# A change to a kernel

A Trainium2 kernel in raw Bass. Each change is traced through the code before it is run; then its result is given, and at the end why.

## The inputs

From the reference program:

~~~python
D_MODEL = 1024
BATCH = 1
SEQ = 256
DEPTH = 2
GRID_W = 64
CTX_LEN = 256
HEAD_DIM = 64
A_Q_HEADS = 8
A_KV_HEADS = 2
B_HEADS = 4
B_KEY_DIM = 128
B_VAL_DIM = 128
HGRN_CHUNK = 32
C_HEADS = 16
NA_ROWS = 8
NA_COLS = 16
D_FF = 2816
CONV_W = 3
ROPE_THETA = 10000.0
Q_BLOCK = 128
EPS = 1e-6
ATTN_SCALE = HEAD_DIM ** -0.5
HGRN_SCALE = B_KEY_DIM ** -0.5
N_EVEN = (DEPTH + 1) // 2
N_ODD = DEPTH // 2
A_Q_W = A_Q_HEADS * HEAD_DIM
A_KV_W = A_KV_HEADS * HEAD_DIM
B_K_W = B_HEADS * B_KEY_DIM
B_V_W = B_HEADS * B_VAL_DIM
EVEN_IN_W = A_Q_W + 2 * A_KV_W + 3 * B_K_W + 2 * B_V_W
EVEN_SPLITS = (A_Q_W, A_Q_W + A_KV_W, A_Q_W + 2 * A_KV_W, A_Q_W + 2 * A_KV_W + B_K_W,
               A_Q_W + 2 * A_KV_W + 2 * B_K_W, A_Q_W + 2 * A_KV_W + 3 * B_K_W,
               A_Q_W + 2 * A_KV_W + 3 * B_K_W + B_V_W)
EVEN_OUT_W = A_Q_W + B_V_W
C_W = C_HEADS * HEAD_DIM
MOBA_HEAD_DIM = 128
MOBA_HEADS = D_MODEL // (2 * MOBA_HEAD_DIM)
MOBA_BLOCK = 256
MOBA_TOPK = 3
GLA_DV = 128
def setup_inputs(seed=0):
    out = dict(first_inputs(seed))
    for name, value in second_inputs(seed + 1).items():
        if name != "x":
            out[name + "_2"] = value
    return out
def setup_inputs(seed=0):
    import zlib
    import numpy as np
    out = dict(_drawn_inputs(seed))
    spreads = {}
    factors = {'even_q_norm': 3.833,
     'even_k_norm': 3.525,
     'odd_rpb': 4.573,
     'ffn_conv_b': 2.834,
     'rpe_bias_2': 3.447,
     'ev_gk_b_2': 8.0,
     'ev_norm_2': 27.238,
     'od_a_log_2': 3.941,
     'od_norm_2': 31.352}
    for name, (base, spread) in spreads.items():
        noise = np.random.default_rng([zlib.crc32(name.encode()), seed]).standard_normal(out[name].shape)
        drawn = base * np.exp(spread * noise) if base else spread * noise
        out[name] = __import__('jax').numpy.asarray(drawn.astype(out[name].dtype))
    for name, factor in factors.items():
        out[name] = (out[name] * factor).astype(out[name].dtype)
    return out
~~~

## The kernel

This version passes the check below. Parts that the changes do not touch are left out, as marked.

~~~python
from contextlib import ExitStack
import numpy as np
import concourse.bass as bass
from concourse import mybir
F32 = mybir.dt.float32
ALU = mybir.AluOpType
ACT = mybir.ActivationFunctionType
AX = mybir.AxisListType.X
# ... lines 9 to 15 stand in the diff
COLS = {}
_n = 0
# ... lines 18 to 30 left out
class Queues:
    def __init__(self, nc, ctx):
        self.nc, self.ctx = nc, ctx
        self.q = {e: [] for e in "pvags"}
        self.sem = {e: ctx.enter_context(nc.semaphore("done_" + e)) for e in "pvag"}
# ... lines 36 to 41 stand in the diff
        return name
    def wait(self, e, toks):
        for t in toks:
            if t is None:
                continue
            if isinstance(t, list):
                self.wait(e, t)
                continue
            s, v = t
            if v == 0:
                continue
            if self.seen[e].get(s, 0) >= v:
                continue
            self.seen[e][s] = v
            self.q[e].append(lambda eng, s=self.sem[s], v=v: eng.wait_ge(s, v))
    def op(self, e, f, *w):
        self.wait(e, w)
# ... lines 59 to 68 stand in the diff
        self.n[sem] += 16
        self.q[e].append(lambda eng, s=self.sem[sem]: eng.dma_start(out, in_).then_inc(s, 16))
# ... lines 71 to 76 stand in the diff
        op, quiet = Q.op, Q.quiet
        def sb(name, shape):
            return ctx.enter_context(nc.sbuf_tensor(name, shape, F32))
        ring = sb("ring", [128, RING, SLOT])
        X = sb("X", [128, 4, 1024])
        HT = sb("HT", [128, 8, 512])
        arena = sb("arena", [128, ARENA])
        ident = sb("ident", [128, 128])
        ones = sb("ones", [128, 128])
# ... lines 86 to 91 stand in the diff
        free = [None] * 8
        bank_at = [0]
# ... lines 94 to 97 left out
        Q.new_sem("small")
        Q.new_sem("outs")
        top = [0]
        def carve(*shape):
            n = int(np.prod(shape))
            a = top[0]
            top[0] += n
            assert top[0] <= ARENA, top[0]
            v = arena[:, a:a + n]
            if len(shape) == 2:
                return v.rearrange("p (a b) -> p a b", b=shape[1])
            if len(shape) == 3:
                return v.rearrange("p (a b c) -> p a b c", b=shape[1], c=shape[2])
            return v
        st_top = [0]
        def cstat(n):
            a = st_top[0]
            st_top[0] += n
# ... lines 116 to 122 stand in the diff
            st_top[0] = 0
            for i in range(8):
                free[i] = None
        def load(dst, src, *w):
            return Q.dma("g", "small", dst, src, *w)
        jobs = [0]
        released = {}
        def weights(*parts):
# ... lines 131 to 137 stand in the diff
                tok = Q.dma("s", f"w{s}", dst(ring[:, s, :]), src)
            return i, ring[:, s, :], tok
# ... lines 140 to 143 left out
        def release(i):
            released[i] = Q.now("p")
        def bank(banks=range(8)):
            banks = list(banks)
            b = banks[bank_at[0] % len(banks)]
            bank_at[0] += 1
            return b
        def mm(o, l, r, start, stop, *w):
            quiet("p", lambda e: e.matmul(o, l, r, start=start, stop=stop), *w)
        def mmi(o, l, r, start, stop, *w):
            return op("p", lambda e: e.matmul(o, l, r, start=start, stop=stop), *w)
        def tr(o, i, *w):
            k = i.shape[0]
            return op("p", lambda e: e.transpose(o, i, ident[0:k, 0:k]), *w)
        def vtt(o, a, b, f, *w, e="v"):
            return op(e, lambda g: g.tensor_tensor(o, a, b, f), *w)
        def vts(o, a, s1, s2, f1, f2, *w, e="v"):
            if f2 is None:
                return op(e, lambda g: g.tensor_scalar(o, a, s1, None, f1), *w)
            return op(e, lambda g: g.tensor_scalar(o, a, s1, s2, f1, f2), *w)
        def stt(o, a, s, b, f1, f2, *w):
            return op("v", lambda g: g.scalar_tensor_tensor(out=o, in0=a, scalar=s, in1=b, op0=f1, op1=f2), *w)
        def red(o, a, f, *w):
            return op("v", lambda g: g.tensor_reduce(o, a, AX, f), *w)
        def recip(o, a, *w):
            return op("v", lambda g: g.reciprocal(o, a), *w)
        def vcopy(o, a, *w, e="v"):
            return op(e, lambda g: g.tensor_copy(o, a), *w)
        def act(o, a, f, *w, scale=1.0, bias=0.0, accum=None):
            if accum is None:
                return op("a", lambda g: g.activation(o, a, f, scale=scale, bias=bias), *w)
            return op("a", lambda g: g.activation(o, a, f, scale=scale, bias=bias, accum_out=accum), *w)
        def copy(e, o, a, *w):
            if e == "a":
                return act(o, a, ACT.Copy, *w)
            return vcopy(o, a, *w, e=e)
        def bc(ap, n, at):
            shape = list(ap.shape)
            return ap.unsqueeze(at).broadcast_to(shape[:at] + [n] + shape[at:])
        def col(name, i, n):
            return colp[:, COLS[name] + i:COLS[name] + i + n]
        def row(name, n, i=0):
            return rowp[:, ROWS[name] + i:ROWS[name] + i + n]
# ... lines 187 to 195 left out
        load(X[:, 0:2, :], xv)
        tI = load(X[:, 2:4, :], cv)
# ... lines 198 to 204 stand in the diff
            for j in range(12):
                i, wt, tw = wtile(src[:, 512 * j:512 * j + 512], 8, 512)
                for m in range(4):
                    o = bk[:, (j * 4 + m) * 2:(j * 4 + m) * 2 + 2]
                    for k in range(8):
                        f = mmi if k == 7 else mm
# ... lines 211 to 217 stand in the diff
            t = vtt(dg, bc(ident[:, :], 8, 1), bc(c, 128, 2), MUL, *w)
# ... lines 219 to 225 left out
        def transposed(tiles, norm, sc, sh):
# ... lines 227 to 234 left out
            for i, t in enumerate(tiles):
# ... lines 236 to 240 left out
                for h in range(2):
# ... lines 242 to 246 left out
                    for c in range(4):
                        k = 4 * h + c
                        o, a = HT[:, k, 128 * t:128 * t + 128], ps[b][:, 128 * c:128 * c + 128]
                        if h == 0:
                            z = vts(o, a, sc(t)[:, k:k + 1], sh(t)[:, k:k + 1], MUL, ADD, tt_)
                        else:
# ... lines 253 to 259 stand in the diff
                for k in range(kc):
                    f = mmi if k == kc - 1 else mm
                    tm = f(ps[b][:, 0:n], lhs(k, t), wt[:, k, c0:c0 + n], k == 0, k == kc - 1, tw, free[b])
                free[b] = evac(t, ps[b][:, 0:n], tm)
        def lin_col(wt, tw, c0, m, rhs, kc, ntok, evac, banks=range(8)):
# ... lines 265 to 272 left out
            def f(t, p, tok):
                flip[0] ^= 1
                return copy("va"[flip[0]], dst(t), p, tok)
            return f
        def evc(dst):
            def f(p, tok):
                flip[0] ^= 1
                return copy("va"[flip[0]], dst, p, tok)
            return f
        def attention(items, scale, nbuf=4):
            P = carve(nbuf, 512)
# ... lines 284 to 287 left out
            S = {}
# ... lines 289 to 355 left out
        def even_mixer():
            W, WO = A["even_w_in"][0], A["even_w_out"][0]
            G_ = carve(4, 512)
# ... lines 359 to 362 left out
            AA = carve(4, 768)
# ... lines 364 to 380 left out
            for dst, c in ((Z[0], 1280), (Z[1], 1792), (V, 2304), (G_, 2816)):
                i, wt, tw = wtile(W[:, c:c + 512], 8, 512)
                if dst is G_:
                    lin_tok(wt, tw, 0, 512, ht_tok, 8, range(4), lambda t, p, tok: act(G_[:, t, :], p, ACT.Silu, tok))
# ... lines 385 to 391 stand in the diff
            cs = carve(2, 64)
# ... lines 393 to 412 left out
            for t in range(4):
                b = bank()
                for h in range(4):
                    t_ = tr(ps[b][:, 128 * h:128 * h + 128], AA[:, t, 128 * h:128 * h + 128], Q.now("v"), free[b])
                free[b] = copy("v", QT[:, :, 128 * t:128 * t + 128], ps[b][:, :].rearrange("p (h c) -> p h c", c=128), t_)
# ... lines 418 to 424 stand in the diff
                B0 = 64 * kv
                for grp in range(2):
                    k0 = 0 if grp == 0 else 256
                    t0 = 2 * grp
                    items.append(dict(
                        q=lambda qt, B0=B0, pr=pr, t0=t0: QT[B0:B0 + 64, pr, 128 * (t0 + qt):128 * (t0 + qt) + 128],
                        k=KT[B0:B0 + 64, k0:512], nk=512 - k0, bias=None,
                        v=lambda kt, k0=k0, kv=kv: AA[:, k0 // 128 + kt, 640 + 64 * kv:704 + 64 * kv],
# ... lines 433 to 439 stand in the diff
            O = carve(4, 512)
# ... lines 441 to 444 left out
            S = carve(512)
# ... lines 446 to 448 left out
            for d in range(2):
# ... lines 450 to 470 left out
                for n, c in enumerate(order):
# ... lines 472 to 524 left out
                    if n < 3:
                        tkl = Q.now("p")
                    if d == 0:
# ... lines 528 to 534 stand in the diff
                tq = heads_rstd(O[:, t, :], 4, 128, 1.0 / 128, EPS, SQ[:, t, :], ss[:, 4 * t:4 * t + 4])
# ... lines 536 to 538 left out
                tq = vtt(O[:, t, :], O[:, t, :], G_[:, t, :], MUL, tq)
                b = bank()
# ... lines 541 to 547 stand in the diff
        def project_out(WO, OT, tiles):
            Y = Yh[0] = carve(4, 1024)
            for h in range(2):
                i, wt, tw = wtile(WO[:, 512 * h:512 * h + 512], 8, 512)
# ... lines 552 to 558 stand in the diff
            DG = carve(8, 128)
            SQ = carve(1024)
# ... lines 561 to 566 left out
            for t in tiles:
                act(SQ, Y[:, t, :], ACT.Square, Q.now("a"), accum=ss[:, t:t + 1])
            tq = rstd_of(ss[:, 0:len(tiles)], len(tiles), 1.0 / 1024, EPS, Q.now("a"))
# ... lines 570 to 576 stand in the diff
            WU, WD = A["ffn_w_up"][l], A["ffn_w_down"][l]
            HID = carve(22, NT)
            CB = carve(4, NT)
            cbf = [None] * 4
            for j in range(11):
# ... lines 582 to 588 left out
                for s in range(2):
# ... lines 590 to 606 left out
                    t = act(CB[:, rg, :], CB[:, rg, :], ACT.Silu, done[1])
# ... lines 608 to 614 stand in the diff
                bs = [4 * h + t for t in tiles]
                for q in range(3):
                    kc = (8, 8, 6)[q]
                    i, wt, tw = wtile(WD[1024 * q:1024 * q + 128 * kc, 512 * h:512 * h + 512], kc, 512)
                    for t in tiles:
                        for k in range(kc):
                            f = mmi if k == kc - 1 else mm
                            tm = f(ps[bs[t]][:, :], HID[:, 8 * q + k, 128 * t:128 * t + 128], wt[:, k, :],
                                   q == 0 and k == 0, q == 2 and k == kc - 1, tw)
# ... lines 624 to 630 stand in the diff
            W, WO = A["odd_w_qkv"][0], A["odd_w_out"][0]
# ... lines 632 to 640 left out
            for j in range(2):
# ... lines 642 to 644 left out
                release(i)
            for j in range(2):
# ... lines 647 to 659 stand in the diff
            gone = {}
            got = {}
# ... lines 662 to 676 left out
        def residual_ln(j, gname, bname, l):
# ... lines 678 to 684 left out
            for t in range(2):
# ... lines 686 to 689 left out
                a = vts(X[:, t, :], X[:, t, :], sm[:, 2 + t:3 + t], None, SUB, None, a)
                a = act(Y[:, t, :], X[:, t, :], ACT.Square, a, accum=ss[:, t:t + 1])
# ... lines 692 to 698 stand in the diff
            VM, GV, GG = carve(2, 512), carve(2, 512), carve(2, 512)
# ... lines 700 to 703 left out
            G = carve(2, 256)
# ... lines 705 to 724 left out
            lin_tok(wt, tw, 0, 512, ht_tok, 8, range(2), lambda t, p, tok: act(GG[:, t, :], p, ACT.Silu, tok))
            release(i)
# ... lines 727 to 733 stand in the diff
                tm = mmi(ps[b][:, 0:256], LR[0:16, 128 * t:128 * t + 128], W2[0:16, :], True, True, tw2)
                vtt(G[:, t, :], ps[b][:, 0:256], row("gkb", 256), ADD, tm)
            L_ = carve(2, 256)
            fl = lambda a: a.rearrange("p a b -> p (a b)")
            t = act(fl(L_), fl(G), ACT.Abs, Q.now("v"))
            t = act(fl(L_), fl(L_), ACT.Exp, t, scale=-1.0)
# ... lines 740 to 746 stand in the diff
            S = carve(2, 128)
            O = carve(2, 512)
# ... lines 749 to 800 left out
            readout(O, 4, GG, "evn", OT, 4, range(2))
            BI = carve(4, 512)
# ... lines 803 to 809 stand in the diff
            ss = cstat(nh * 2)
            SQ = carve(nh * 128)
            for t in tiles:
# ... lines 813 to 817 left out
                for q in range(nh // 4):
                    b = bank()
                    for h in range(4):
                        x0 = 512 * q + 128 * h
# ... lines 822 to 828 stand in the diff
            QC, KC, VC = QKV
            GATE = carve(2, 1024)
# ... lines 831 to 848 left out
            for j in range(2):
                i, wt, tw = wtile(W[:, 3072 + 512 * j:3584 + 512 * j], 8, 512)
                lin_tok(wt, tw, 0, 512, ht_tok, 8, range(2),
                        lambda t, p, tok, j=j: act(GATE[:, t, 512 * j:512 * j + 512], p, ACT.Silu, tok))
                release(i)
# ... lines 854 to 860 stand in the diff
            fl = lambda a: a.rearrange("p a b -> p (a b)")
# ... lines 862 to 885 left out
            SQ, RN = carve(512), carve(512)
            for D in (QC, KC):
                for j in range(4):
# ... lines 889 to 891 left out
                    tm = mmi(ps[b][:, :], ones[:, :], SQ, True, True, t)
                    t = vts(RN, ps[b][:, :], EPS, None, ADD, None, tm)
# ... lines 894 to 900 stand in the diff
                        b = bank()
# ... lines 902 to 908 stand in the diff
            E, T, U, W1, B_, ATT, KBG, VB, WV, KCT, QG, KEND, S = (carve(4, 128) for _ in range(13))
            scale = 128 ** -0.5
# ... lines 911 to 917 left out
            for gq in range(2):
                h0 = 4 * gq
                for t in range(2):
# ... lines 921 to 969 left out
                    for c in range(2):
# ... lines 971 to 984 left out
                        if t == 0 or c == 0:
# ... lines 986 to 990 left out
                            else:
                                for h in range(4):
# ... lines 993 to 1021 stand in the diff
                vts(gt, v, thr, None, ALU.is_gt, None)
                vts(eq, v, thr, None, ALU.is_equal, None)
                red(s[:, 0:1], gt, ADD)
                vts(s[:, 1:2], s[:, 0:1], -1.0, float(k), MUL, ADD)
# ... lines 1026 to 1070 stand in the diff
                    wt = half(g)(slot)
                    b = 2 * r + g
                    for m in range(2):
                        for k in range(8):
                            f = mmi if k == 7 else mm
                            tm = f(ps[b][:, 256 * m:256 * m + 256], wt[:, k, 128 * m:128 * m + 128], h2(k),
# ... lines 1077 to 1136 stand in the diff
            for half in range(2):
# ... lines 1138 to 1140 left out
                Q.wait("a", [t])
# ... lines 1142 to 1149 left out
        for l in range(2):
# ... lines 1151 to 1153 left out
            for half in range(2):
# ... lines 1155 to 1159 left out
                Q.wait("v", [Q.now("v")])
                Q.wait("a", [Q.now("v")])
# ... lines 1162 to 1176 left out
        Q.wait("s", [t])
# ... lines 1178 to 1195 left out
        def _(e):
# ... lines 1197 to 1204 stand in the diff
    c["rope"] = np.concatenate([np.cos(ang), np.sin(ang)], 1).astype(np.float32)
# ... lines 1206 to 1249 left out
        A[name] = I[name]
def kernel(**inputs):
    import concourse.bacc as _bacc
    from concourse.bass_utils import run_bass_kernel_spmd as _run
    I = {k: np.asarray(v) for k, v in inputs.items()}
    A = shape_constants()
# ... lines 1256 to 1276 left out
        A[name] = I[name]
# ... lines 1278 to 1281 left out
    for name, a in A.items():
        a = np.ascontiguousarray(a)
        arrays[f"in_{name}"] = a
        aps[name] = nc.dram_tensor(f"in_{name}", a.shape, mybir.dt.from_np(a.dtype), kind="ExternalInput").ap()
    if STAGE == 0:
        aps["cws"] = nc.dram_tensor("cws", [2, 64, 256], F32, kind="Internal").ap()
# ... lines 1288 to 1291 left out
~~~

## The check

Each version is built for the chip and then run in the instruction-level simulator with its race detector on. The run must end, and the outputs must be finite and agree with the reference within bounds. A version can fail by a data race, a semaphore race, a deadlock, NaN or inf, wrong values, a read of memory that it has not written, or a refusal by the build. The simulator fills memory that was never written with NaN and refuses most reads of bytes that still belong to an earlier tile.

## Change 1, to the kernel above

~~~diff
--- before.py
+++ after.py
@@ -9,7 +9,8 @@
 MUL, ADD, SUB, MAX, MIN = ALU.mult, ALU.add, ALU.subtract, ALU.max, ALU.min
 RING = 5
 SLOT = 4096
-ARENA = 22100
+ARENA = 22000
+CAP = 64
 EPS = 1e-6
 ALPHA = float(4 ** 0.25)
 NEXP = 64
@@ -36,6 +37,7 @@
         self.n = {e: 0 for e in "pvag"}
         self.seen = {e: {} for e in "pvags"}
         self.chained = "vag"
+        self.pe_count = 0
     def new_sem(self, name):
         self.sem[name] = self.ctx.enter_context(self.nc.semaphore(name))
         self.n[name] = 0
@@ -59,10 +61,12 @@
         if e in self.chained:
             self.wait(e, [(e, self.n[e])])
         self.n[e] += 1
+        self.pe_count += e == "p"
         self.q[e].append(lambda eng, s=self.sem[e]: f(eng).then_inc(s, 1))
         return (e, self.n[e])
     def quiet(self, e, f, *w):
         self.wait(e, w)
+        self.pe_count += e == "p"
         self.q[e].append(lambda eng: f(eng))
     def dma(self, e, sem, out, in_, *w):
         self.wait(e, w)
@@ -71,6 +75,28 @@
         return (sem, self.n[sem])
     def now(self, e):
         return (e, self.n[e])
+    def enter_if(self, flag, tok, name):
+        self.wait("s", [tok])
+        saved = (self.q, self.sem, self.n, self.seen)
+        self.q = {e: [] for e in "pvags"}
+        self.sem = {k: self.ctx.enter_context(self.nc.semaphore(f"{name}_{k}")) for k in self.sem}
+        self.n = {k: 0 for k in self.sem}
+        self.seen = {e: {} for e in "pvags"}
+        self.flag = flag
+        return saved
+    def wait_outer(self, e, saved, tok):
+        s, v = saved[1][tok[0]], tok[1]
+        self.q[e].append(lambda eng: eng.wait_ge(s, v))
+    def leave_if(self, saved):
+        body, flag = self.q, self.flag
+        self.q, self.sem, self.n, self.seen = saved
+        def run(eng, inner):
+            v = eng.value_load(flag, min_val=0, max_val=1 << 20)
+            with eng.If(v > 0):
+                for f in inner:
+                    f(eng)
+        for e in "pvags":
+            self.q[e].append(lambda eng, inner=body[e]: run(eng, inner))
 def program(nc, A, out):
     with ExitStack() as ctx:
         Q = Queues(nc, ctx)
@@ -86,6 +112,7 @@
         colp = sb("colp", [128, NCOL])
         rowp = sb("rowp", [128, NROW])
         mod = sb("mod", [128, 48, 2])
+        flag = ctx.enter_context(nc.sbuf_tensor("flag", [128, 2], mybir.dt.int32))
         csil = sb("csil", [128, 8, 4])
         st = sb("st", [128, 256])
         ps = [ctx.enter_context(nc.psum_tensor(f"ps{i}", [128, 512], F32)) for i in range(8)]
@@ -116,7 +143,8 @@
             assert st_top[0] <= 256
             return st[:, a:a + n]
         small_open = [None]
-        def fence():
+        def fence(name=""):
+            MARKS.append((name, Q.pe_count))
             toks = [Q.now(e) for e in "pvag"] + [Q.now("small")]
             for e in "pvag":
                 Q.wait(e, toks)
@@ -131,7 +159,7 @@
             i = jobs[0]
             jobs[0] += 1
             s = i % RING
-            if i >= RING:
+            if i - RING in released:
                 Q.wait("s", [released.pop(i - RING)])
             tok = None
             for dst, src in parts:
@@ -198,7 +226,9 @@
         op("v", lambda g: g.memset(ones[:, :], 1.0))
         for i, nm in enumerate(("c", "c_ctx", "c_2", "c_2")):
             act(csil[:, :, i], col(nm, 0, 8), ACT.Silu, tI)
-        fence()
+        fence("rstd_of")
+        def mod_of(l):
+            return mod
         def modulate(src, bname, l, which):
             b = bank()
             bk = ps[b]
@@ -211,7 +241,7 @@
                         t = f(o, wt[:, k, m * 128:m * 128 + 128], csil[:, k, which:which + 2], k == 0, k == 7, tw)
                 release(i)
             vtt(mod[:, :, :], bk[:, 0:96].rearrange("p (a b) -> p a b", b=2), bc(col(bname, 48 * l, 48), 2, 2), ADD, t)
-            fence()
+            fence("modulate")
         def scaled(dst, j, which, wname, l):
             return stt(dst, mod[:, 8 * j:8 * j + 8, which], 1.0, col(wname, 8 * l, 8), ADD, MUL)
         def spread(dst, c, dg, *w):
@@ -253,7 +283,7 @@
                             z = act(o, a, ACT.Identity, tt_, scale=sc(t)[:, k:k + 1], bias=sh(t)[:, k:k + 1])
                     free[b] = z
                 used[i % 2] = tt_
-            fence()
+            fence("transposed")
         def lin_tok(wt, tw, c0, n, lhs, kc, tiles, evac, banks=range(8)):
             for t in tiles:
                 b = bank(banks)
@@ -385,7 +415,7 @@
                 else:
                     lin_tok(wt, tw, 0, 512, ht_tok, 8, range(4), ev(lambda t, dst=dst: dst[:, t, :]))
                 release(i)
-            fence()
+            fence("e")
             OT = HT
             SQ = carve(640)
             ROT = carve(2, 320)
@@ -418,7 +448,7 @@
                 b = bank()
                 t_ = tr(ps[b][:, 0:128], AA[:, t, 512:640], free[b])
                 free[b] = copy("a", KT[:, 128 * t:128 * t + 128], ps[b][:, 0:128], t_)
-            fence()
+            fence("e")
             items = []
             for h in range(8):
                 kv, pr = h // 4, h % 4
@@ -433,7 +463,7 @@
                         nd=64, base=64 * (h % 2),
                         out=OT[64 * (h % 2):64 * (h % 2) + 64, h // 2, 256 * grp:256 * grp + 256]))
             attention(items, 0.125)
-            fence()
+            fence("e")
             top[0] = keep
             GG = carve(4, 512)
             KTT = carve(4, 512)
@@ -528,7 +558,7 @@
                         free[bo] = copy("v", O[:, c, :], ps[bo][:, :], Q.now("p"))
                     else:
                         free[bo] = vtt(O[:, c, :], O[:, c, :], ps[bo][:, :], ADD, Q.now("p"))
-                fence()
+                fence("e")
             ss = cstat(16)
             SQ = GG
             for t in range(4):
@@ -541,7 +571,7 @@
                 for h in range(4):
                     t_ = tr(ps[b][:, 128 * h:128 * h + 128], O[:, t, 128 * h:128 * h + 128], tq, free[b])
                 free[b] = copy("a", OT[:, 4:8, 128 * t:128 * t + 128], ps[b][:, :].rearrange("p (h c) -> p h c", c=128), t_)
-            fence()
+            fence("e")
             top[0] = 0
             project_out(WO, OT, range(4))
         Yh = [None]
@@ -552,7 +582,7 @@
                 lin_tok(wt, tw, 0, 512, lambda k, t: OT[:, k, 128 * t:128 * t + 128], 8, tiles,
                         ev(lambda t: Y[:, t, 512 * h:512 * h + 512]))
                 release(i)
-            fence()
+            fence("project_out")
         def residual_rms(j, wname, l, tiles):
             Y = Yh[0]
             R = carve(2, 1024)
@@ -570,7 +600,7 @@
             for t in tiles:
                 a = stt(Y[:, t, :], Y[:, t, :], ss[:, t:t + 1], R[:, t // 2, :], MUL, MUL, tq, tg)
                 vtt(X[:, t, :], X[:, t, :], Y[:, t, :], ADD, a)
-            fence()
+            fence("residual_rms")
         def conv_ffn(l, tiles):
             NT = 128 * len(tiles)
             ns = len(tiles) // 2
@@ -608,7 +638,7 @@
                     t = vtt(HID[:, m, :], CB[:, rg, :], CB[:, ra, :], MUL, t, done[0], e="g")
                     cbf[ra] = cbf[rg] = t
                 release(i)
-            fence()
+            fence("e")
             top[0] = 22 * NT
             Y = Yh[0] = carve(4, 1024)
             for h in range(2):
@@ -624,7 +654,7 @@
                         if q == 2:
                             copy("va"[t % 2], Y[:, t, 512 * h:512 * h + 512], ps[bs[t]][:, :], tm)
                     release(i)
-            fence()
+            fence("e")
             if len(tiles) == 4:
                 top[0] = 0
         def odd_mixer():
@@ -647,13 +677,13 @@
                 i, wt, tw = wtile(W[:, 2048 + 512 * j:2560 + 512 * j], 8, 512)
                 lin_tok(wt, tw, 0, 512, ht_tok, 8, range(4), ev(lambda t, j=j: V[:, t, 512 * j:512 * j + 512]))
                 release(i)
-            fence()
+            fence("odd_mixer")
             OT = HT
             attention(biased(BI, A["bias1"], 16, lambda h, qt: QT[64 * (h % 2):64 * (h % 2) + 64, h // 2, 128 * qt:128 * qt + 128],
                              lambda h: KT[64 * (h % 2):64 * (h % 2) + 64, h // 2, :], 512,
                              lambda h, kt: V[:, kt, 64 * h:64 * h + 64], 64,
                              lambda h: 64 * (h % 2), lambda h: OT[64 * (h % 2):64 * (h % 2) + 64, h // 2, 0:256]), 0.125)
-            fence()
+            fence("odd_mixer")
             top[0] = 0
             project_out(WO, OT, range(2))
         def biased(BI, src, nh, q, k, nk, v, nd, base, outf):
@@ -692,7 +722,7 @@
                 a = rstd_of(ss[:, t:t + 1], 1, 1.0 / 1024, 1e-5, a)
                 a = stt(X[:, t, :], X[:, t, :], ss[:, t:t + 1], R[:, 1, :], MUL, MUL, a, t2)
                 vtt(X[:, t, :], X[:, t, :], R[:, 2, :], ADD, a, t3)
-            fence()
+            fence("residual_ln")
         def moba_gla():
             W, WO = A["ev_w_in_2"][0], A["ev_w_out_2"][0]
             QM, KM = carve(4, 256), carve(4, 256)
@@ -727,7 +757,7 @@
             i, wt, tw = wtile(W[:, 3072:3088], 8, 16)
             lin_col(wt, tw, 0, 16, h2, 8, 256, lambda p, tok: vcopy(LR[0:16, :], p, tok))
             release(i)
-            fence()
+            fence("moba_gla")
             OT = HT
             for t in range(2):
                 b = bank()
@@ -740,7 +770,7 @@
             t = act(fl(L_), fl(L_), ACT.Ln, t, bias=1.0)
             t = stt(fl(G), fl(G), 0.0, fl(L_), MIN, SUB, t)
             tg = vts(fl(G), fl(G), 1.0 / 16, None, MUL, None, t)
-            fence()
+            fence("moba_gla")
             EB, EN, QE, KE = (carve(2, 128) for _ in range(4))
             KEND = carve(256)
             AT = carve(4, 64)
@@ -803,7 +833,7 @@
             attention(biased(BI, A["bias2"], 4, lambda h, qt: QM[:, h, 128 * qt:128 * qt + 128], lambda h: KM[:, h, :],
                              256, lambda h, kt: VM[:, kt, 128 * h:128 * h + 128], 128, lambda h: 0,
                              lambda h: OT[:, h, 0:256]), 128 ** -0.5)
-            fence()
+            fence("moba_gla")
             top[0] = 0
             project_out(WO, OT, range(2))
         def readout(O, nh, G, wname, OT, c0, tiles):
@@ -822,7 +852,7 @@
                         t_ = tr(ps[b][:, 128 * h:128 * h + 128], O[:, t, x0:x0 + 128], tq, free[b])
                     free[b] = copy("a", OT[:, c0 + 4 * q:c0 + 4 * q + 4, 128 * t:128 * t + 128],
                                    ps[b][:, :].rearrange("p (h c) -> p h c", c=128), t_)
-            fence()
+            fence("readout")
         def deltanet():
             W, WO = A["od_w_in_2"][0], A["od_w_out_2"][0]
             QKV = [carve(8, 256) for _ in range(3)]
@@ -854,7 +884,7 @@
             i, wt, tw = wtile(W[:, 4096:4112], 8, 16)
             lin_tok(wt, tw, 0, 16, ht_tok, 8, range(2), lambda t, p, tok: vcopy(BA[:, t, :], p, tok))
             release(i)
-            fence()
+            fence("e")
             VT = HT[:, 0:4, :].rearrange("p (t a) b -> p t (a b)", t=2)
             KT = HT[:, 4:8, :].rearrange("p (t a) b -> p t (a b)", t=2)
             O = VT
@@ -894,7 +924,7 @@
                     t = act(RN, RN, ACT.Ln, t)
                     t = act(RN, RN, ACT.Exp, t, scale=-0.5)
                     vtt(dv, dv, RN, MUL, t)
-            fence()
+            fence("e")
             for D, dst in ((KC, KT), (VC, VT)):
                 for t in range(2):
                     for q in range(2):
@@ -902,7 +932,7 @@
                         for h in range(4):
                             tm = tr(ps[b][:, 128 * h:128 * h + 128], D[:, 4 * q + h, 128 * t:128 * t + 128], free[b])
                         free[b] = copy("va"[q], dst[:, t, 512 * q:512 * q + 512], ps[b][:, :], tm)
-            fence()
+            fence("e")
             top[0] -= 1024
             vc = fl(VC)
             EGR, ET, AA, AAT = (vc[:, 512 * i:512 * i + 512].rearrange("p (h c) -> p h c", c=128) for i in range(4))
@@ -993,29 +1023,40 @@
                                     ts = stt(S[:, h, :], S[:, h, :], EGR[:, h, 64 * c + 63:64 * c + 64],
                                              ps[b][:, 128 * h:128 * h + 128], MUL, ADD, tm)
                             free[b] = ts
-            fence()
+            fence("each")
             OT = QC
             readout(O, 8, GATE, "odn", OT, 0, range(2))
             top[0] = 2048
             project_out(WO, OT, range(2))
             return
         def moe(l):
-            CWB = carve(NEXP, 256)
-            SG = carve(2, 512)
-            HI = carve(2, 512)
-            lo = top[0]
-            SC, SEL, MS, GT, EQ, CU = (carve(2, 64) for _ in range(6))
+            OVW = carve(2, 64)
+            base = top[0]
+            TRI, IOTA = carve(128), carve(64)
+            tc = load(TRI, A["cst"][:, 128:256])
+            tc = load(IOTA, A["cst"][:, 256:320])
+            XG = carve(2, 8, 512)
+            SEL = carve(2, 2, 512)
+            SEW = carve(2, 2, 512)
+            YB = carve(2, 1024)
+            SGT = carve(2, 256)
+            HID = carve(2, 256)
+            TT = carve(2, 512)
+            SG, HI = carve(512), carve(512)
+            SC, SL, MS, GT, EQ, CU, RK = (carve(2, 64) for _ in range(7))
             M8 = carve(2, 64)
             GS, GM, G8 = carve(2, 8), carve(2, 8), carve(2, 8)
             sv = cstat(16)
+            cscale = carve(8)
+            vts(cscale, mod_of(1)[:, 32:40, 0], 1.0, None, ADD, None)
+            cshift = mod_of(1)[:, 24:32, 0]
+            fl = lambda a: a.rearrange("p a b -> p (a b)")
+            h2 = lambda k: HT[:, k, 0:256]
             i, wt, tw = wtile(A["moe_router_w_2"][l], 8, 64)
             lin_tok(wt, tw, 0, 64, ht_tok, 8, range(2), lambda t, p, tok: act(SC[:, t, :], p, ACT.Exp, tok, scale=-1.0),
                     banks=(0, 1))
             release(i)
-            fl = lambda a: a.rearrange("p a b -> p (a b)")
-            t_ = vts(fl(SC), fl(SC), 1.0, None, ADD, None, Q.now("a"))
-            t_ = recip(fl(SC), fl(SC), t_)
-            vtt(SEL, SC, bc(row("rb", 64, 64 * l), 2, 1), ADD, t_)
+            tsc = Q.now("a")
             def choose(mask, v, k, v8, gt, eq, cu, s):
                 op("v", lambda g: g.max(v8, v))
                 thr = v8[:, k - 1:k]
@@ -1026,45 +1067,203 @@
                 op("v", lambda g: g.tensor_tensor_scan(cu, ones[:, 0:v.shape[1]], eq, 0.0, MUL, ADD))
                 stt(eq, cu, s[:, 1:2], eq, ALU.is_le, MUL)
                 return vtt(mask, gt, eq, ADD)
+            def shared():
+                half = lambda i: (lambda sl: sl[:, 2048 * i:2048 * i + 2048].rearrange("p (k n) -> p k n", n=256))
+                i, slot, tw = weights((half(0), A["sh_w_gate_2"][l].rearrange("(k p) n -> p k n", p=128)),
+                                      (half(1), A["sh_w_up_2"][l].rearrange("(k p) n -> p k n", p=128)))
+                tok = []
+                for g in range(2):
+                    wt = half(g)(slot)
+                    for m in range(2):
+                        for k in range(8):
+                            f = mmi if k == 7 else mm
+                            tm = f(ps[2 + g][:, 256 * m:256 * m + 256], wt[:, k, 128 * m:128 * m + 128], h2(k),
+                                   k == 0, k == 7, tw, free[2 + g])
+                    tok.append(tm)
+                release(i)
+                return tok
+            def shared_down(tok):
+                a = act(SG, ps[2][:, :], ACT.Silu, tok[0])
+                free[2] = a
+                t = free[3] = vtt(HI, SG, ps[3][:, :], MUL, a, tok[1])
+                i, slot, tw = weights((lambda sl: sl[:, 0:2048].rearrange("p (k n) -> p k n", n=1024),
+                                       A["sh_w_down_2"][l].rearrange("(k p) n -> p k n", p=128)))
+                wt = slot.rearrange("p (k n) -> p k n", n=1024)
+                hv = HI.rearrange("p (f t) -> p f t", t=256)
+                for tt_ in range(2):
+                    for h in range(2):
+                        for f in range(2):
+                            quiet("p", lambda e, o=ps[4 + 2 * tt_ + h][:, :], a=hv[:, f, 128 * tt_:128 * tt_ + 128],
+                                  b=wt[:, f, 512 * h:512 * h + 512], s=f == 0:
+                                  e.matmul(o, a, b, start=s, stop=False, skip_group_check=True), tw, t)
+                op("p", lambda e: e.matmul(ps[0][0:32, 0:32], ident[0:32, 0:32], ident[0:32, 0:32], start=True, stop=True),
+                   free[0])
+                release(i)
+            tok = shared()
+            t_ = vts(fl(SC), fl(SC), 1.0, None, ADD, None, tsc)
+            t_ = recip(fl(SC), fl(SC), t_)
+            vtt(SL, SC, bc(row("rb", 64, 64 * l), 2, 1), ADD, t_)
+            shared_down(tok)
             for t in range(2):
                 m8 = M8[:, t, :].rearrange("p (g k) -> p g k", k=8)
                 for g in range(8):
-                    op("v", lambda e, t=t, g=g, m8=m8: e.max(m8[:, g, :], SEL[:, t, 8 * g:8 * g + 8]))
+                    op("v", lambda e, t=t, g=g, m8=m8: e.max(m8[:, g, :], SL[:, t, 8 * g:8 * g + 8]))
                 vtt(GS[:, t, :], m8[:, :, 0], m8[:, :, 1], ADD)
                 choose(GM[:, t, :], GS[:, t, :], 4, G8[:, t, :], GT[:, t, 0:8], EQ[:, t, 0:8], CU[:, t, 0:8], sv[:, 0:2])
-                gb = bc(GM[:, t, :], 8, 2)
                 e8 = lambda a: a[:, t, :].rearrange("p (g k) -> p g k", k=8)
-                vtt(e8(MS), e8(SEL), gb, MUL)
+                vtt(e8(MS), e8(SL), bc(GM[:, t, :], 8, 2), MUL)
                 vts(GS[:, t, :], GM[:, t, :], -1.0, 1e30, ADD, MUL)
                 vtt(e8(MS), e8(MS), bc(GS[:, t, :], 8, 2), ADD)
-                choose(MS[:, t, :], MS[:, t, :], 6, G8[:, t, :], GT[:, t, :], EQ[:, t, :], CU[:, t, :], sv[:, 0:2])
-                vtt(MS[:, t, :], MS[:, t, :], SC[:, t, :], MUL)
+                tm_ = choose(SL[:, t, :], MS[:, t, :], 6, G8[:, t, :], GT[:, t, :], EQ[:, t, :], CU[:, t, :], sv[:, 0:2])
+                vtt(MS[:, t, :], SL[:, t, :], SC[:, t, :], MUL)
                 red(sv[:, 2:3], MS[:, t, :], ADD)
                 vts(sv[:, 2:3], sv[:, 2:3], 1e-20, None, ADD, None)
                 recip(sv[:, 3:4], sv[:, 2:3])
                 tq = vts(MS[:, t, :], MS[:, t, :], sv[:, 3:4], 2.5, MUL, MUL)
-            tw_ = tq
-            def route():
-                tm = tr(ps[2][0:64, 0:128], MS[:, 0, :], tw_)
-                tm = tr(ps[2][0:64, 128:256], MS[:, 1, :])
-                t = free[2] = vcopy(CTB[0:64, :], ps[2][0:64, 0:256], tm)
-                t = Q.dma("g", "small", A["cws"][l], CTB[0:64, :], t)
-                Q.wait("g", [t])
-                src = A["cws"][l:l + 1, :, :].rearrange("a e t -> a (e t)").broadcast_to([128, NEXP * 256])
-                return Q.dma("g", "small", fl(CWB), src)
+            a = mmi(ps[1][:, 0:64], TRI, SL[:, 0, :], True, True, tm_, tc, free[1])
+            mm(ps[1][:, 64:128], TRI, SL[:, 1, :], True, False)
+            a = mmi(ps[1][:, 64:128], ones[:, :], SL[:, 0, :], False, True)
+            a = stt(fl(RK), ps[1][:, 0:128], 1.0, fl(SL), ADD, MUL, a)
+            free[1] = a
+            a = vts(fl(RK), fl(RK), -1.0, None, ADD, None, a)
+            a = vts(fl(GT), fl(RK), float(CAP), None, ALU.is_ge, None, a)
+            b_ = vtt(fl(OVW), fl(GT), fl(MS), MUL, a, tq)
+            b_ = red(sv[:, 4:5], fl(GT), ADD, a)
+            a = mmi(ps[1][:, 0:1], ones[:, :], sv[:, 4:5], True, True, b_, free[1])
+            tflag = free[1] = vcopy(flag[:, l:l + 1], ps[1][:, 0:1], a)
+            bfree = [None, None]
+            sel_t = {}
+            gat = {}
+            def select(q):
+                r = q % 2
+                for t in range(2):
+                    sv_ = SEL[:, r, t, :].rearrange("p (e c) -> p e c", c=64)
+                    a = vtt(sv_, bc(IOTA, 8, 1), bc(RK[:, t, 8 * q:8 * q + 8], 64, 2), ALU.is_equal, bfree[r])
+                    wv = SEW[:, r, t, :].rearrange("p (e c) -> p e c", c=64)
+                    a = vtt(wv, sv_, bc(MS[:, t, 8 * q:8 * q + 8], 64, 2), MUL, a, bfree[r], e="g")
+                sel_t[q] = [a, Q.now("v")]
+            def gather(q, k):
+                r = q % 2
+                b = bank((0, 1, 2, 3))
+                mm(ps[b][:, :], X[:, 0, 128 * k:128 * k + 128], SEL[:, r, 0, :], True, False, free[b], sel_t[q])
+                a = mmi(ps[b][:, :], X[:, 1, 128 * k:128 * k + 128], SEL[:, r, 1, :], False, True)
+                free[b] = act(XG[:, r, k, :], ps[b][:, :], ACT.Identity, a, bfree[r], scale=cscale[:, k:k + 1],
+                              bias=cshift[:, k:k + 1])
+                gat[q] = free[b]
+            hid, hfree, tts, ttfree, ys, yfree, downs = {}, [None] * 2, {}, [None] * 2, {}, [None] * 2, {}
+            def up(j):
+                q, r = j // 4, j % 2
+                half = lambda i: (lambda sl: sl.rearrange("p (k n) -> p k n", n=512)[:, :, 256 * i:256 * i + 256])
+                got = []
+                for s in range(2):
+                    n = 2 * j + s
+                    got.append(weights((half(0), A["moe_w_gate_2"][l, n].rearrange("(k p) n -> p k n", p=128)),
+                                       (half(1), A["moe_w_up_2"][l, n].rearrange("(k p) n -> p k n", p=128))))
+                b = bank((0, 1, 2, 3))
+                for k in range(8):
+                    for s in range(2):
+                        i, slot, tw = got[s]
+                        x0 = 128 * (j % 4) + 64 * s
+                        f = mmi if k == 7 else mm
+                        tm = f(ps[b][64 * s:64 * s + 64, :], XG[:, q % 2, k, x0:x0 + 64],
+                               slot.rearrange("p (k n) -> p k n", n=512)[:, k, :], k == 0, k == 7, tw, free[b], gat[q])
+                release(got[0][0])
+                release(got[1][0])
+                if j % 4 == 3:
+                    bfree_gather[q % 2] = tm
+                a = act(SGT[:, r, :], ps[b][:, 0:256], ACT.Silu, tm, hid.get(j - 2))
+                free[b] = hid[j] = vtt(HID[:, r, :], SGT[:, r, :], ps[b][:, 256:512], MUL, a, hfree[r])
+            bfree_gather = [None, None]
+            def turn(j):
+                q, r = j // 4, j % 2
+                b = bank((0, 1, 2, 3))
+                for f in range(2):
+                    tr(ps[b][:, 128 * f:128 * f + 128], HID[:, r, 128 * f:128 * f + 128], hid[j], free[b], ttfree[r])
+                for t in range(2):
+                    x0 = 128 * (j % 4)
+                    tm = tr(ps[b][:, 256 + 128 * t:384 + 128 * t], SEW[:, q % 2, t, x0:x0 + 128])
+                hfree[r] = tm
+                if j % 4 == 3:
+                    bfree[q % 2] = [tm, bfree_gather[q % 2]]
+                free[b] = tts[j] = copy("a", TT[:, r, :], ps[b][:, :], tm, ttfree[r])
+            def down(j):
+                r = j % 2
+                i, slot, tw = weights((lambda sl: sl.rearrange("p (k n) -> p k n", n=1024),
+                                       A["moe_w_down_2"][l, 2 * j:2 * j + 2].rearrange("e (k p) n -> p (e k) n", p=128)))
+                wt = slot.rearrange("p (k n) -> p k n", n=1024)
+                for h in range(2):
+                    b = bank((0, 1, 2, 3))
+                    for f in range(2):
+                        for s in range(2):
+                            fn = mmi if f == 1 else mm
+                            tm = fn(ps[b][64 * s:64 * s + 64, :], TT[:, r, 128 * f + 64 * s:128 * f + 64 * s + 64],
+                                    wt[:, 2 * s + f, 512 * h:512 * h + 512], f == 0, f == 1, tw, tts[j], free[b])
+                    free[b] = copy("v", YB[:, r, 512 * h:512 * h + 512], ps[b][:, :], tm, yfree[r])
+                ys[j] = free[b]
+                release(i)
+            def scatter(j):
+                r = j % 2
+                for t in range(2):
+                    for h in range(2):
+                        tm = op("p", lambda e, o=ps[4 + 2 * t + h][:, :], a=TT[:, r, 256 + 128 * t:384 + 128 * t],
+                                b=YB[:, r, 512 * h:512 * h + 512]:
+                                e.matmul(o, a, b, start=False, stop=j == 31, skip_group_check=True), ys[j])
+                yfree[r] = ttfree[r] = tm
+            select(0)
+            for k in range(8):
+                gather(0, k)
+            for j in range(32 + 3):
+                q = j // 4
+                if j < 32:
+                    up(j)
+                    if j % 4 == 1 and q < 7:
+                        select(q + 1)
+                if 2 <= j < 34:
+                    down(j - 2)
+                if 1 <= j < 33:
+                    turn(j - 1)
+                if j < 32 and q < 7:
+                    for k in ((), (0, 1), (2, 3, 4), (5, 6, 7))[j % 4]:
+                        gather(q + 1, k)
+                if j >= 3:
+                    scatter(j - 3)
+            fence("moe")
+            top[0] = base
+            general(l, OVW, tflag)
+            top[0] = 0
+            Y = Yh[0] = carve(4, 1024)
+            for t in range(2):
+                for h in range(2):
+                    copy("va"[h], Y[:, t, 512 * h:512 * h + 512], ps[4 + 2 * t + h][:, :])
+            fence("moe")
+        def general(l, OVW, tflag):
+            CWB = carve(NEXP, 256)
+            SG = carve(2, 512)
+            HI = carve(2, 512)
             CTB = carve(256)
-            gu = {}
+            fl = lambda a: a.rearrange("p a b -> p (a b)")
+            outer = Q.now("p")
+            saved = Q.enter_if(flag[0:1, l:l + 1], tflag, f"g{l}")
+            saved_jobs, saved_rel = jobs[0], dict(released)
+            Q.wait_outer("s", saved, outer)
+            jobs[0] = 0
+            released.clear()
+            for i in range(RING):
+                released[i - RING] = None
+            tm = tr(ps[2][0:64, 0:128], OVW[:, 0, :])
+            tm = tr(ps[2][0:64, 128:256], OVW[:, 1, :])
+            t = free[2] = vcopy(CTB[0:64, :], ps[2][0:64, 0:256], tm)
+            t = Q.dma("g", "small", A["cws"][l], CTB[0:64, :], t)
+            Q.wait("g", [t])
+            src = A["cws"][l:l + 1, :, :].rearrange("a e t -> a (e t)").broadcast_to([128, NEXP * 256])
+            routed = Q.dma("g", "small", fl(CWB), src)
             hid = {}
             hifree = [None, None]
             h2 = lambda k: HT[:, k, 0:256]
+            half = lambda i: (lambda sl: sl[:, 2048 * i:2048 * i + 2048].rearrange("p (k n) -> p k n", n=256))
             def up(n):
-                if n == 0:
-                    wg, wu = A["sh_w_gate_2"][l], A["sh_w_up_2"][l]
-                else:
-                    wg, wu = A["moe_w_gate_2"][l, n - 1], A["moe_w_up_2"][l, n - 1]
-                half = lambda i: (lambda sl: sl[:, 2048 * i:2048 * i + 2048].rearrange("p (k n) -> p k n", n=256))
-                i, slot, tw = weights((half(0), wg.rearrange("(k p) n -> p k n", p=128)),
-                                      (half(1), wu.rearrange("(k p) n -> p k n", p=128)))
+                i, slot, tw = weights((half(0), A["moe_w_gate_2"][l, n].rearrange("(k p) n -> p k n", p=128)),
+                                      (half(1), A["moe_w_up_2"][l, n].rearrange("(k p) n -> p k n", p=128)))
                 tok = []
                 r = n % 2
                 for g in range(2):
@@ -1077,60 +1276,43 @@
                                    k == 0, k == 7, tw, free[b])
                     tok.append(tm)
                 release(i)
-                a = act(SG[:, r, :], ps[2 * r][:, :], ACT.Silu, tok[0], hid.get(n - 2))
-                free[2 * r] = a
-                if n == 0:
-                    t = vtt(HI[:, r, :], SG[:, r, :], ps[1][:, :], MUL, a, tok[1])
-                    free[1] = t
-                else:
-                    t = vtt(SG[:, r, :], SG[:, r, :], ps[2 * r + 1][:, :], MUL, a, tok[1])
-                    free[2 * r + 1] = t
-                    t = vtt(HI[:, r, :].rearrange("p (f t) -> p f t", t=256),
-                            SG[:, r, :].rearrange("p (f t) -> p f t", t=256), bc(CWB[:, n - 1, :], 2, 1), MUL,
-                            t, routed, hifree[r], e="g")
-                hid[n] = t
-            down_at = {}
+                a = free[2 * r] = act(SG[:, r, :], ps[2 * r][:, :], ACT.Silu, tok[0], hid.get(n - 2))
+                t = free[2 * r + 1] = vtt(SG[:, r, :], SG[:, r, :], ps[2 * r + 1][:, :], MUL, a, tok[1])
+                hid[n] = vtt(HI[:, r, :].rearrange("p (f t) -> p f t", t=256),
+                             SG[:, r, :].rearrange("p (f t) -> p f t", t=256), bc(CWB[:, n, :], 2, 1), MUL,
+                             t, routed, hifree[r], e="g")
+            at = {}
             def down(n):
-                if n == 0:
-                    i, slot, tw = weights((lambda sl: sl[:, 0:2048].rearrange("p (k n) -> p k n", n=1024),
-                                           A["sh_w_down_2"][l].rearrange("(k p) n -> p k n", p=128)))
-                    off = 0
-                elif n % 2 == 1:
-                    wd = A["moe_w_down_2"][l, n - 1:n + 1]
-                    i, slot, tw = weights((lambda sl: sl.rearrange("p (e k n) -> p (e k) n", k=2, n=1024),
-                                           wd.rearrange("e (k p) n -> p (e k) n", p=128)))
-                    down_at[n + 1] = (i, slot, tw)
-                    off = 0
-                else:
-                    i, slot, tw = down_at[n]
-                    off = 2
+                if n % 2 == 0:
+                    at[0] = weights((lambda sl: sl.rearrange("p (k n) -> p k n", n=1024),
+                                     A["moe_w_down_2"][l, n:n + 2].rearrange("e (k p) n -> p (e k) n", p=128)))
+                i, slot, tw = at[0]
                 wt = slot.rearrange("p (k n) -> p k n", n=1024)
                 r = n % 2
                 hv = HI[:, r, :].rearrange("p (f t) -> p f t", t=256)
                 for t in range(2):
                     for h in range(2):
                         for f in range(2):
-                            fn = mmi if f == 1 else mm
-                            tm = fn(ps[4 + 2 * t + h][:, :], hv[:, f, 128 * t:128 * t + 128],
-                                    wt[:, off + f, 512 * h:512 * h + 512], n == 0 and f == 0, n == NEXP and f == 1,
-                                    tw, hid[n])
+                            tm = op("p", lambda e, o=ps[4 + 2 * t + h][:, :], a=hv[:, f, 128 * t:128 * t + 128],
+                                    b=wt[:, 2 * r + f, 512 * h:512 * h + 512]:
+                                    e.matmul(o, a, b, start=False, stop=True, skip_group_check=True), tw, hid[n])
                 hifree[r] = tm
-                if n == 0 or n % 2 == 0:
+                if r == 1:
                     release(i)
-                return tm
             up(0)
-            routed = route()
-            for n in range(1, NEXP + 1):
+            for n in range(1, NEXP):
                 up(n)
                 down(n - 1)
-            tm = down(NEXP)
-            fence()
-            top[0] = 0
-            Y = Yh[0] = carve(4, 1024)
-            for t in range(2):
-                for h in range(2):
-                    copy("va"[h], Y[:, t, 512 * h:512 * h + 512], ps[4 + 2 * t + h][:, :], tm)
-            fence()
+            down(NEXP - 1)
+            toks = [Q.now(e) for e in "pvag"] + [Q.now("small")]
+            for e in "pvags":
+                Q.wait(e, toks)
+            Q.leave_if(saved)
+            jobs[0] = saved_jobs
+            released.clear()
+            released.update(saved_rel)
+            for i in range(8):
+                free[i] = None
         def second_layer(l):
             top[0] = 0
             modulate(A["ada_w_2"][l], "adab", l, 2)
@@ -1197,8 +1379,11 @@
             for f in Q.q["s"]:
                 f(e)
 STAGE = 0
+MARKS = []
 def shape_constants():
-    c = {"cst": np.eye(128, dtype=np.float32)}
+    i = np.arange(128)
+    c = {"cst": np.concatenate([np.eye(128), i[:, None] < i[None, :], np.broadcast_to(np.arange(64), (128, 64))], 1)
+         .astype(np.float32)}
     t = np.arange(256)
     inv = (np.float32(10000.0) ** (-np.arange(16, dtype=np.float32) / np.float32(16))).astype(np.float32)
     ang = np.concatenate([(t // 64).astype(np.float32)[:, None] * inv, (t % 64).astype(np.float32)[:, None] * inv], 1)
~~~

### Trace

1. The hunks, in order.
   - ARENA 22100→22000, CAP added.
   - Queues: PE counter, plus `enter_if`, `wait_outer` and `leave_if` (new semaphores, queues swapped).
   - New `flag` tile, [128,2] int32.
   - `fence` takes a name.
   - `weights` now waits only `if i - RING in released`.
   - Many fences are only named.
   - `moe` is rewritten: shared expert into banks 4..7, router, ranks, one-hot SEL/SEW, then a pipeline `up`/`turn`/`down`/`scatter` over 32 expert pairs.
   - `general` is an overflow path under an If.
   - `cst` widens to [128,320].

2. Space. In `moe`: OVW 128, TRI+IOTA 192, XG 8192, SEL 2048, SEW 2048, YB 2048, SGT 512, HID 512, TT 1024, SG+HI 1024, seven tiles 896, M8 128, GS/GM/G8 48, cscale 8. The sum is 18808 of 22000 words. `general` adds 16384+1024+1024+256 to 128, giving 18816. Both fit if `top` starts near 0. `flag` costs 8 bytes while the arena shrinks by 400.

3. Does the loosened `weights` guard drop a needed wait? `up` requests two jobs and releases both, and `down` requests one and releases it. With RING = 5, job i-5 always belongs to an earlier, already released call. In `general`, `down(0)` holds job 2 until `down(1)`. Job 7 is requested in `up(5)`, after that release. The pop always finds its token.

4. Are the ranks right? TRI[i,j] = i<j, so `ps[1][:, 0:64]` counts earlier tokens. The second tile adds `ones`·SL[:,0] with start False after its own start True, on columns 64:128. That start clears bits, not data, as the Trainium skill's PSUM page says, so columns 0:64 survive. RK = (count+1)·SL-1 is -1 for unselected tokens, which never equals IOTA. Arithmetic correct.

5. PSUM groups. `shared_down` opens banks 4..7 with start on f == 0, and later scatters use start=False there. In `moe` itself, everything else goes to 0..3. In `up`, s=0 writes partitions 0..63 and s=1 writes 64..127 of one bank, interleaved. The PSUM page clears bits per bank and quadrant written, so the two groups stay independent.

6. `flag`. It is written by `tflag = free[1] = vcopy(flag[:, l:l+1], ps[1][:, 0:1], a)`. Engines p, v, a, g pass `fence("moe")`, which waits on v. `s` waits through `self.wait("s", [tok])`. All five loads follow the write. Inside the If, `wait_outer` holds the weight DMAs until the outer PE work ends, and every engine waits on all inner tokens at the end. Ordering around the If holds.

7. SEL, SEW and XG rings. Slot r is rewritten by `select(q+1)` at j = 4q+1. `bfree[r]` was set by `turn(4q-1)` in trip 4q, one trip earlier, and includes the last `up` of block q-1. The Pool engine's read of SEL reached PE through `sel_t`. No gap here.

8. SGT, HID, YB rings. SGT waits on `hid.get(j - 2)`. HID waits on `hfree[r]`, set by `turn(j-2)` in trip j-1. YB of pair j is filled in trip j+2, read by `scatter(j)` in trip j+3 and rewritten by `down(j+2)` in trip j+4, with `yfree[r]` set in between. Two slots suffice for these.

9. TT ring. `TT = carve(2, 512)`. Writer: `free[b] = tts[j] = copy("a", TT[:, r, :], ps[b][:, :], tm, ttfree[r])`. Readers: `down(j)` takes columns 0:256, and `scatter(j)` takes `TT[:, r, 256 + 128 * t:384 + 128 * t]`. The token is set only by `yfree[r] = ttfree[r] = tm` in `scatter`. Is the token the right one when the slot is rewritten?
   - Trip 1: `turn(0)` writes TT[0].
   - Trip 2: `down(0)` reads TT[0]; `turn(1)` writes TT[1].
   - Trip 3: `up(3)`, `down(1)`, then `turn(2)` writes TT[0] with `ttfree[0]` still None. After the gathers, `scatter(0)` reads TT[0, 256:512].
   
   The slot is live from trip j+1 through the end of trip j+3, and `turn(j+2)` is issued in trip j+3 ahead of `scatter(j)`. Two slots do not cover that span.

10. Does another wait order the copy of `turn(2)` against `scatter(0)`? The scatter waits only on `ys[j]`, here the DVE copies of `down(0)`. Bank calls count from the first gather: gathers 0..7, `up(0)` 8, `up(1)` 9, `turn(0)` 10, gathers 11–12, `up(2)` 13, `down(0)` 14–15, `turn(1)` 16, gathers 17–19, `up(3)` 20, `down(1)` 21–22, `turn(2)` 23, gathers 24–26. Modulo 4, calls 24, 25, 26 reuse the banks of 20, 21, 22, whose free tokens are DVE ones. None is `tts[2]`. PE first waits on `tts[2]` in the next trip, by the bank reuse in `up(4)` or by `down(2)`. The ACT copy waits on `tm` of `turn(2)`, which precedes `scatter(0)` on PE. So the ACT write and the PE read of the same bytes are unordered both ways.

11. A middle trip, J=16: `turn(15)` writes TT[1] with `ttfree[1]` from `scatter(11)`, and then `scatter(13)` reads TT[1]. No gather lies between them at J%4 = 0. The last overlap is J=32: `turn(31)` against `scatter(29)`. If the copy lands first, the scatter applies pair j+2's routing to pair j's outputs, which would be finite and wrong. If it lands later, the values may be right, but the pair is still unordered.

12. Remaining places. `cst` is now 320 wide and the identity's load line is left out, so its slice is not shown. TRI and IOTA waits reach DVE through PE's wait on `tc`. `Y` reads banks 4..7 after the fence and the If.

13. Weighing: the TT reuse is present on every schedule from trip 3 on, with no wait between writer and reader. Wrong values are a consequence on some timings. The race detector should meet the access pair first, ACT write of TT[0] against PE read by `scatter(0)`. The forecast is a data race.

Verdict before the run: it fails with a data race (chance of passing: 4 in 100).

### Result

The version failed with a data race.

~~~text
RaceCondition: Single-core race (core 0)
READ(arena) without proper synchronization with prior op WRITE(arena) which is Activation instruction #628, but this READ is only synchronized with Activation instructions through #627.
Prior Instruction I-22392 : ACT Activation wait:S[done_a]>=627 out=[dt.float32@arena_set+15680:[[22000, 128], [1, 512]]] in=[dt.float32@ps2_set:[[512, 128], [1, 512]], 0, 1, 0] func=ActivationFunctionType.Copy  update:S[done_a]++1
Current Instruction I-4860 :  PE Matmult out=[dt.float32@ps4_set:[[512, 128], [1, 512]]] in=[dt.float32@arena_set+12608:[[22000, 128], [1, 512]], dt.float32@arena_set+15936:[[22000, 128], [1, 128]]] start_tensor_calc=False stop_tensor_calc=False tile_size=(128, 128) tile_position=(0, 0)  update:S[done_p]++1
~~~

## Trying a fix

Step 9 of the trace found this fault: the message's WRITE is Activation #628, copying all of TT[0] at arena offset 15680; its READ is PE's scatter matmul at 15936, the slot's columns from 256, synchronized only through Activation #627.

~~~diff
--- before.py
+++ after.py
@@ -1221,4 +1221,6 @@
                 if 2 <= j < 34:
                     down(j - 2)
+                if j >= 3:
+                    scatter(j - 3)
                 if 1 <= j < 33:
                     turn(j - 1)
@@ -1226,6 +1228,4 @@
                     for k in ((), (0, 1), (2, 3, 4), (5, 6, 7))[j % 4]:
                         gather(q + 1, k)
-                if j >= 3:
-                    scatter(j - 3)
             fence("moe")
             top[0] = base
~~~

`scatter(j - 3)` now sets `ttfree[r]` before `turn(j - 1)` reuses that TT slot, so the ACT copy waits for the last reader. The scatter needs only `ys[j - 3]`, produced one trip earlier, so no waiting cycle appears; YB reuse still follows `yfree`. No space or semaphore is added. The remaining risk is a fault first met later, in the flag load, the conditional overflow path or the outputs. Chance of passing: 83 in 100.

The patched version passed the check.

The pass confirms that issuing `scatter(j - 3)` before `turn(j - 1)` removes the reported race, and no later fault showed in this check; the patched version was not run on a chip. The patch cures the fault. It gives up the old issue order: the transposes of `turn` now wait for that scatter. Three TT slots, indexed modulo 3 with three `ttfree` entries, would keep that order, at 512 more words; this was not run.

## Why change 1 failed

A slot may be rewritten only where the rewrite is ordered after every earlier reader, for example by a wait on it, through a chain of waits, or by engine order where that suffices. The rule comes from the Trainium skill's architecture page, by which engines run in parallel and synchronize only through semaphores, and from the code's tokens. Before the change there was no TT: `up(n)` waited on `hifree[r]`, set by `down(n - 2)` one trip earlier. On a chip, an early copy gives the scatter SEW columns of another pair. Making the scatter wait for the copy would quiet only the race detector: the scatter would then always read the routing of pair j+2, and the values would be wrong.

The trace in hindsight. The forecast before the first run was right. Step 9 decided it, by the live span of TT against two slots, and step 10 closed the last escape: recounted, `turn(2)` is bank call 23, gathers take 24 to 26, and their banks carry DVE tokens from 20 to 22. The result's offsets settle step 2's "if `top` starts near 0": OVW begins at 0. Step 12 leaves the identity's load line open as left out; the patched version carries that line unchanged, and it passed. The trace named no second fault, and the run of the patched version showed none; step 11's wrong values would follow from the same race.

To carry over. In a software pipeline over a two-slot ring, list every reader of each slot with its trip, and check that the rewrite is ordered after each of them. Where a stored token is to give that order, it must cover the last reader and be stored before the line that rewrites the slot takes it; where it does not, look for another wait that gives the order, as step 10 does.
